# A change to a kernel

A Trainium2 kernel in Tile for eight cores. Each change is traced through the code before it is run; then its result is given, and at the end why.

## The inputs

From the reference program:

~~~python
D_MODEL = 1024
BATCH = 1
SEQ = 1024
DEPTH = 1
CHUNK = 64
D_MIX = D_MODEL
A_HEADS = 8
A_HEAD_DIM = 64
A_WIDTH = A_HEADS * A_HEAD_DIM
IDX_HEADS = 8
IDX_DIM = 32
TOPK_MAX = 256
B_HEADS = 4
B_KEY_DIM = 64
B_VAL_DIM = 128
B_WIDTH = B_HEADS * B_VAL_DIM
B_KEY_WIDTH = B_HEADS * B_KEY_DIM
GATE_RANK = 16
GATE_NORMALIZER = 16.0
N_BUCKETS = 32
MAX_DISTANCE = 128
D_FF = ((8 * D_MODEL + 3 * 256 - 1) // (3 * 256)) * 256
EPS = 1e-6
NEG = -1e30
SPLIT_SIZES = (
    A_WIDTH, A_WIDTH, A_WIDTH,
    IDX_HEADS * IDX_DIM, IDX_DIM, IDX_HEADS,
    B_KEY_WIDTH, B_KEY_WIDTH, B_WIDTH,
    GATE_RANK, B_WIDTH,
)
D_IN = sum(SPLIT_SIZES)
kernel_name = "hymba_dsa_gla_streaming_block"
_drawn_inputs = setup_float32
def setup_float32(seed: int = 0) -> dict:
    key = jax.random.key(0)
    ks = jax.random.split(key, 16)
    f32 = jnp.float32
    nrm = lambda k, shape, s: jax.random.normal(k, shape, f32) * s
    return {
        "x": nrm(ks[0], (BATCH, SEQ, D_MODEL), 1.0),
        "norm_mix": 1.0 + nrm(ks[1], (DEPTH, D_MODEL), 0.02),
        "w_in": nrm(ks[2], (DEPTH, D_MODEL, D_IN), D_MODEL ** -0.5),
        "w_gate_up": nrm(ks[3], (DEPTH, GATE_RANK, B_KEY_WIDTH), GATE_RANK ** -0.5),
        "b_gate": nrm(ks[4], (DEPTH, B_KEY_WIDTH), 0.01),
        "gla_norm": 1.0 + nrm(ks[5], (DEPTH, B_WIDTH), 0.02),
        "w_out": nrm(ks[6], (DEPTH, D_MIX, D_MODEL), D_MIX ** -0.5),
        "rel_bias": nrm(ks[7], (N_BUCKETS, A_HEADS), 0.2),
        "norm_ffn": 1.0 + nrm(ks[8], (DEPTH, D_MODEL), 0.02),
        "w_ffn_gate": nrm(ks[9], (DEPTH, D_MODEL, D_FF), D_MODEL ** -0.5),
        "w_ffn_up": nrm(ks[10], (DEPTH, D_MODEL, D_FF), D_MODEL ** -0.5),
        "w_ffn_down": nrm(ks[11], (DEPTH, D_FF, D_MODEL), D_FF ** -0.5),
        "norm_final": 1.0 + nrm(ks[12], (D_MODEL,), 0.02),
    }
def setup_float32(seed=0):
    import zlib
    import numpy as np
    out = dict(_drawn_inputs(seed))
    spreads = {}
    factors = {'b_gate': 8.0, 'gla_norm': 6.463, 'rel_bias': 4.689, 'norm_ffn': 4.352, 'norm_final': 2.89}
    for name, (base, spread) in spreads.items():
        noise = np.random.default_rng([zlib.crc32(name.encode()), seed]).standard_normal(out[name].shape)
        drawn = base * np.exp(spread * noise) if base else spread * noise
        out[name] = __import__('jax').numpy.asarray(drawn.astype(out[name].dtype))
    for name, factor in factors.items():
        out[name] = (out[name] * factor).astype(out[name].dtype)
    return out
def setup_inputs():
    return {k: jnp.asarray(v).astype(jnp.bfloat16) for k, v in setup_float32(0).items()}
~~~

## The kernel

This version passes the check below. Parts that the changes do not touch are left out, as marked.

~~~python
import math
from contextlib import ExitStack
import ml_dtypes
import numpy as np
import concourse.bass as bass
import concourse.tile as tile
from concourse import mybir
F32 = mybir.dt.float32
BF = mybir.dt.bfloat16
AF = mybir.ActivationFunctionType
ALU = mybir.AluOpType
AX = mybir.AxisListType
PSUM = bass.MemoryType.PSUM
NEG = -1e30
GROUP = [list(range(8))]
EPS = 1e-6
C_QA, C_KA, C_VA, C_QI, C_KI, C_WI, C_QB, C_KB, C_VB, C_GD, C_OG, C_END = (
    0, 512, 1024, 1536, 1792, 1824, 1832, 2088, 2344, 2856, 2872, 3384)
def input_shard_spec():
    return {"x": (None, ("core_a", "core_b", "hbm"), None)}
def _bucket(rel):
    n = np.abs(rel)
    nf = np.maximum(n, 1).astype(np.float32)
    large = 8 + (np.log(nf / np.float32(8)) / np.float32(math.log(16)) * np.float32(8)).astype(np.int32)
    return np.where(rel > 0, 16, 0) + np.where(n < 8, n, np.minimum(large, 15))
NR = 7
def _tables():
# ... lines 28 to 32 left out
    ident = np.eye(128, dtype=np.float32)
# ... lines 34 to 37 left out
    rest = 1.0 - tri
    cf = np.concatenate([tri, tric, rest, np.ones((128, 1))], axis=1).astype(np.float32) * np.float32(-1.0 / 16.0)
    vm = np.zeros((8, 128, 1024), np.float32)
    fl = np.zeros((8, 128, 64), np.float32)
    for r in range(8):
        vm[r, :, : (7 - r) * 128] = NEG
        vm[r, :64, 960:] = NEG
        fl[r, :, :r] = 1.0
        for half in range(2):
            rows = slice(64 * half, 64 * half + 64)
# ... lines 48 to 51 left out
            fl[r, rows, 9] = 1.00001 / n
            fl[r, rows, 10] = -dn * 1.0001
            fl[r, rows, 11] = (up + dn) * 1.0002
            fl[r, rows, 12] = 3e38 if n > 256 else -1e29
        fl[r, :, 16], fl[r, :, 17] = 1.0, -1.0
        for i in range(NR + 1):
            fl[r, :, 18 + 2 * i] = 3.0 ** -(i + 1)
            fl[r, :, 19 + 2 * i] = -2.0 * 3.0 ** -(i + 1)
        fl[r, :, 40:48] = np.arange(8)
    j = np.arange(1024)
    tie = np.stack([-(j // 256) * 256.0, -(j % 256) * 1.0]).astype(np.float32) * np.float32(2.0 ** -60)
    bf = lambda a: a.astype(ml_dtypes.bfloat16)
    return bf(oh), bf(ident), cf, bf(vm), fl, bf(tie)
def kernel(tc, ins, outs):
    nc = tc.nc
# ... lines 67 to 69 left out
    cf_d = nc.inline_tensor(cf_np, name="cf_const")
    vm_d = nc.inline_tensor(vm_np, name="vm_const")
# ... lines 72 to 74 left out
    pid = nc.partition_id()
    V, S, G, T, SP = nc.vector, nc.scalar, nc.gpsimd, nc.tensor, nc.sync
    with ExitStack() as es:
        pool = es.enter_context(tc.tile_pool(name="p", bufs=1))
        wk2 = es.enter_context(tc.tile_pool(name="wk2", bufs=2))
        big = es.enter_context(tc.tile_pool(name="big", bufs=1))
        psa = es.enter_context(tc.tile_pool(name="psa", bufs=2, space=PSUM))
        psb = es.enter_context(tc.tile_pool(name="psb", bufs=4, space=PSUM))
        dram = es.enter_context(tc.tile_pool(name="dr", bufs=1, space=bass.MemoryType.DRAM))
        def sb(shape, dt, name):
            return pool.tile(shape, dt, name=name)
        def pa(name="pa"):
            return psa.tile([128, 1024], F32, name=name, tag="pa")
        def pb(name="pb"):
            return psb.tile([128, 512], F32, name=name, tag="pb")
        def pt(name="pt"):
            return psb.tile([128, 512], F32, name=name, tag="pb")[:].bitcast(BF).rearrange("p (k r) -> p k r", k=8)
# ... lines 92 to 97 left out
        def rt(reg, shape, dt, name, at=None):
            n = 1
            for d in shape[1:]:
                n *= d
            nbytes = (n * (4 if dt == F32 else 2) + 31) // 32 * 32
            if at is not None:
                return big.tile(shape, dt, name=name, offset=at)
            t_ = big.tile(shape, dt, name=name, offset=cur[reg])
            cur[reg] += nbytes
            assert cur[reg] <= lim[reg], (reg, name, cur[reg] - lim[reg])
            return t_
        done = []
        def after(later, earlier):
            tc.add_manual_dep(later.ins, earlier.ins.name, mybir.DependencyInfo(mybir.DependencyClass.Sync, mybir.DependencyReason.DATA), reason="load order")
        def load(out, in_, lag=3):
            d_ = SP.dma_start(out=out, in_=in_)
            if len(done) >= lag + 4:
                after(d_, done[-lag])
            done.append(d_)
            return d_
        woff = [A0]
        def win(c0, c1, name):
            n = c1 - c0
            t_ = big.tile([128, 8, n], BF, name=name, offset=woff[0])
            woff[0] += (8 * n * 2 + 31) // 32 * 32
            return t_, w_in[0, :, c0:c1].rearrange("(k p) c -> p k c", p=128)
# ... lines 124 to 127 left out
        ident = sb([128, 128], BF, "ident")
        load(ident[:], id_d[:, :])
        w_idx, src = win(C_QI, C_QB, "w_idx")
        load(w_idx[:], src)
        w_gd, src = win(C_GD, C_OG, "w_gd")
        load(w_gd[:], src)
        wgu = sb([16, 256], BF, "wgu")
        load(wgu[:], ins["w_gate_up"][0, :, :])
        bgt = sb([1, 256], BF, "bgt")
        load(bgt[:], ins["b_gate"][0:1, :])
        flt = sb([128, 64], F32, "flt")
        SP.dma_start(out=flt[:], in_=fl_d[bass.ds(pid, 1), :, :].rearrange("o p c -> (o p) c"))
        oht = rt("B", [32, 384], BF, "oht")
        load(oht[:], oh_d[:, :])
        rbt = sb([32, 8], BF, "rbt")
        load(rbt[:], ins["rel_bias"][:, :])
        tiet = sb([2, 1024], BF, "tiet")
        load(tiet[:], tie_d[:, :])
        w_b, src = win(C_QB, C_VB, "w_b")
        load(w_b[:], src)
        cft = sb([128, 385], F32, "cft")
        kbuf = rt("C", [128, 15, 4, 128], BF, "kbuf")
        VB0 = cur["C"]
        vbuf = rt("C", [128, 15, 512], BF, "vbuf")
        vwin = rt("C", [128, 8, 512], BF, "vwin")
        kib = rt("C", [128, 15, 128], BF, "kib")
        nb = rt("D", [128, 8, 256], BF, "nb")
        D1 = cur["D"]
        qz = rt("E", [128, 8, 128], BF, "qz")
        gz = rt("B", [128, 2, 4, 128], BF, "gz")
        epsn = sb([128, 2], F32, "epsn")
# ... lines 159 to 164 left out
        V.memset(kib[:, 0:7, :].bitcast(F32), 0.0)
        V.memset(qz[:].bitcast(F32), 0.0)
        G.memset(gz[:].bitcast(F32), 0.0)
        G.memset(kbuf[:, 0:7, :, :].bitcast(F32), 0.0)
        G.memset(vbuf[:, 0:7, :].bitcast(F32), 0.0)
        def rstd_of(ss, n, name):
            ms = sb(list(ss.shape), F32, name + "_ms")
            G.tensor_scalar(out=ms[:], in0=ss, scalar1=1.0 / n, scalar2=EPS, op0=ALU.mult, op1=ALU.add)
            r_ = sb(list(ss.shape), F32, name + "_r")
            G.tensor_tensor(out=r_[:], in0=ms[:], in1=epsn[:, 0:1].to_broadcast(list(ss.shape)), op=ALU.pow)
            return r_
        def scaled_transpose(xg, r_, name, hT):
            dg = sb([128, 128], F32, name + "_dg")
            p1 = pt()
            for k in range(8):
                T.transpose(p1[:, k, :], xg[:, k * 128:(k + 1) * 128], ident[:])
            V.tensor_scalar(out=dg[:], in0=ident[:], scalar1=r_[:, 0:1], scalar2=None, op0=ALU.mult)
            prb = pb()
            T.matmul(prb[:, 0:128], lhsT=onesf[:], rhs=dg[:], start=True, stop=True)
            rb = sb([128, 128], F32, name + "_rb")
            S.copy(out=rb[:], in_=prb[:, 0:128])
            for q in range(2):
                V.tensor_tensor(out=hT[:, q * 4:q * 4 + 4, :], in0=p1[:, q * 4:q * 4 + 4, :], in1=rb[:].unsqueeze(1).to_broadcast([128, 4, 128]), op=ALU.mult)
        sq = rt("B", [128, 1024], BF, "sq")
        ss0 = sb([128, 1], F32, "ss0")
        S.activation(out=sq[:], in_=xt[:], func=AF.Square, accum_out=ss0[:])
        r0 = rstd_of(ss0[:], 1024, "r0")
        xg = rt("B", [128, 1024], BF, "xg")
        V.tensor_tensor(out=xg[:], in0=xt[:], in1=gbc[:], op=ALU.mult)
        hT = rt("B", [128, 8, 128], BF, "hT")
        scaled_transpose(xg, r0, "r0", hT)
        rb8 = rt("B", [32, 8, 128], BF, "rb8")
        G.tensor_copy(out=rb8[:], in_=rbt[:].unsqueeze(2).to_broadcast([32, 8, 128]))
        wki4 = rt("B", [128, 8, 128], BF, "wki4")
        for c in range(4):
            V.tensor_copy(out=wki4[:, :, c * 32:(c + 1) * 32], in_=w_idx[:, :, 256:288])
        pk = pb()
        for k in range(8):
            T.matmul(pk[:, 0:128], lhsT=wki4[:, k, :], rhs=hT[:, k, :], start=(k == 0), stop=(k == 7))
        kis = rt("B", [128, 128], BF, "kis")
        kev = S.copy(out=kis[:], in_=pk[:, 0:128])
        w_vb, src = win(C_VB, C_GD, "w_vb")
        after(load(w_vb[:], src), kev)
        load(cft[:], cf_d[:, :])
        vmt = sb([128, 1024], BF, "vmt")
        SP.dma_start(out=vmt[:], in_=vm_d[bass.ds(pid, 1), :, :].rearrange("o p c -> (o p) c"))
        w_k, src = win(C_KA, C_VA, "w_k")
        load(w_k[:], src)
        w_v, src = win(C_VA, C_QI, "w_v")
        load(w_v[:], src)
        w_q, src = win(C_QA, C_KA, "w_q")
        load(w_q[:], src)
        w_og, src = win(C_OG, C_END, "w_og")
# ... lines 218 to 220 left out
        nfb = sb([128, 1024], BF, "nfb")
        load(nfb[:], ins["norm_ffn"][0, :].partition_broadcast(128))
        with tc.collective(replica_groups=GROUP, shared_outs=[kib[:, 7:15, :]], sems=1) as cc:
            (rs,) = cc.sems
            cc.remote_dma_broadcast_einops(kib[:, 7:15, :], kis[:], remote_sem=rs, repeat="R p f -> S p R f")
            pq = pb()
            for t in range(2):
                for k in range(8):
                    T.matmul(pq[:, t * 128:(t + 1) * 128], lhsT=w_idx[:, k, t * 128:(t + 1) * 128], rhs=hT[:, k, :], start=(k == 0), stop=(k == 7))
            for k in range(8):
                T.matmul(pq[:, 256:264], lhsT=hT[:, k, :], rhs=w_idx[:, k, 288:296], start=(k == 0), stop=(k == 7))
# ... lines 232 to 267 left out
            nbd = dram.tile([128, 8, 384], BF, name="nbd")
            SP.dma_start(out=nbd[:], in_=nbs[:])
            nbv = nbd[:]
            skew = bass.AP(nbv.tensor, nbv.offset + 127, [[8 * 384 - 1, 128], [384, 8], [1, 256]])
            SP.dma_start(out=nb[:], in_=skew)
            pqk = pb()
            for k in range(8):
                T.matmul(pqk[:], lhsT=hT[:, k, :], rhs=w_b[:, k, :], start=(k == 0), stop=(k == 7))
            qb = rt("B", [128, 256], F32, "qb")
            S.mul(out=qb[:], in_=pqk[:, 0:256], mul=0.125)
            kb = rt("B", [128, 256], F32, "kb")
            S.copy(out=kb[:], in_=pqk[:, 256:512])
            cc.wait_inc(rs, 16, acquire=[kib[:, 7:15, :]])
        kwin = rt("B", [128, 8, 128], BF, "kwin")
        V.tensor_copy(out=kwin[:], in_=kib[:, bass.ds(pid, 8), :])
        x_ = pa("x_")
        for c in range(2):
# ... lines 285 to 288 left out
        rsw = sb([128, 16], F32, "rsw")
        def qk_pair(u):
            dst = [pb("pd"), pb("pd")]
            for i in range(2):
                c, t, j = units[u + i]
                js = slice(32 * j, 32 * j + 32)
                kw = kwin[js, c * 4:c * 4 + 4, :].rearrange("p s k -> p (s k)")
                if c == 0:
                    T.matmul(dst[i][:], lhsT=qT[js, t, :], rhs=kw, start=True, stop=True, tile_position=(32 * j, 0))
                else:
                    T.matmul(dst[i][:, 0:448], lhsT=qT[js, t, :], rhs=kw[:, 0:448], start=True, stop=True, tile_position=(32 * j, 0))
                    T.matmul(dst[i][:, 448:512], lhsT=qT2[js, t, :], rhs=kw[:, 448:512], start=True, stop=True, tile_position=(32 * j, 0))
            for i in range(2):
                rls[u + i] = rt("D", [128, 512], BF, f"rl{u + i}", at=D1 + ((u + i) % 8) * 1024)
                if i == 0:
                    S.activation(out=rls[u][:], in_=dst[0][:], func=AF.Relu, accum_out=rsum[:, u:u + 1])
                else:
                    V.tensor_scalar(out=rls[u + 1][:], in0=dst[1][:], scalar1=0.0, scalar2=None, op0=ALU.max, op1=ALU.add, accum_out=rsum[:, u + 1:u + 2])
        def add_pair(u):
            for i in range(2):
                c, t, j = units[u + i]
                T.matmul(x_[:, c * 512:(c + 1) * 512], lhsT=dw[:, 4 * t + j, :], rhs=rls[u + i][:], start=False, stop=(t == 1 and j == 3))
        qk_pair(0)
        for u in range(2, 16, 2):
            qk_pair(u)
            add_pair(u - 2)
        add_pair(14)
        s12 = sb([128, 2], F32, "s12")
        jv = rt("D", [128, 1024], BF, "jv", at=D1 + 8192)
        ja = rt("D", [128, 1024], BF, "ja", at=D1 + 10240)
        S.activation(out=ja[:], in_=x_[:], func=AF.Square, accum_out=s12[:, 1:2])
        xs = rt("E", [128, 1024], F32, "xs")
        V.tensor_tensor(out=xs[:], in0=x_[:], in1=vmt[:], op=ALU.add)
        V.tensor_tensor_reduce(out=rsw[:], in0=rsum[:], in1=wi[:].rearrange("p c t j -> p (c t j)"), op0=ALU.mult, op1=ALU.add, scale=1.0, scalar=0.0, accum_out=s12[:, 0:1])
        me = sb([128, 2], F32, "me")
        sg_ = sb([128, 1], F32, "sg_")
        lo = sb([128, 1], F32, "lo")
        w0 = sb([128, 1], F32, "w0")
        wr = sb([128, NR + 1, 2], F32, "wr")
        tb = sb([128, 2], F32, "tb")
        base = sb([128, 2], F32, "base")
        lo1 = sb([128, 1], F32, "lo1")
        pa_ = sb([128, 1], F32, "pa_")
        pb_ = sb([128, 1], F32, "pb_")
        cA = sb([128, 1], F32, "cA")
        cB = sb([128, 1], F32, "cB")
        V.tensor_tensor(out=me[:], in0=s12[:], in1=flt[:, 8:10], op=ALU.mult)
        V.scalar_tensor_tensor(out=sg_[:], in0=me[:, 0:1], scalar=me[:, 0:1], in1=me[:, 1:2], op0=ALU.mult, op1=ALU.subtract)
        V.tensor_scalar(out=sg_[:], in0=sg_[:], scalar1=-1.0, scalar2=0.0, op0=ALU.mult, op1=ALU.max)
        G.tensor_tensor(out=sg_[:], in0=sg_[:], in1=epsn[:, 1:2], op=ALU.pow)
        V.tensor_scalar(out=w0[:], in0=sg_[:], scalar1=flt[:, 11:12], scalar2=None, op0=ALU.mult)
        V.tensor_scalar(out=wr[:].rearrange("p n c -> p (n c)"), in0=flt[:, 18:18 + 2 * (NR + 1)], scalar1=w0[:, 0:1], scalar2=None, op0=ALU.mult)
        V.scalar_tensor_tensor(out=lo[:], in0=sg_[:], scalar=flt[:, 10:11], in1=me[:, 0:1], op0=ALU.mult, op1=ALU.add)
        V.scalar_tensor_tensor(out=tb[:], in0=flt[:, 16:18], scalar=lo[:, 0:1], in1=wr[:, 0, :], op0=ALU.mult, op1=ALU.add)
        def h_vb():
            pvb = pb()
            for k in range(8):
                T.matmul(pvb[:], lhsT=hT[:, k, :], rhs=w_vb[:, k, :], start=(k == 0), stop=(k == 7))
            S.copy(out=vb[:], in_=pvb[:])
            pc = [pb(), pb()]
            st_["pc"] = pc
            T.matmul(pc[0][:, 0:256], lhsT=cft[:, 256:384], rhs=sp[:], start=True, stop=True)
            T.matmul(pc[0][:, 256:512], lhsT=cft[:, 0:128], rhs=sp[:], start=True, stop=True)
            T.matmul(pc[1][:, 0:256], lhsT=cft[:, 128:256], rhs=sp[:], start=True, stop=True)
            for t in range(2):
                T.matmul(pc[1][:, 256 + t:257 + t], lhsT=sp[:, t * 128:(t + 1) * 128], rhs=cft[:, 384:385], start=True, stop=True)
            S.activation(out=ed[:], in_=pc[0][:, 0:256], func=AF.Exp)
            S.activation(out=dc[:], in_=pc[1][:, 256:258], func=AF.Exp)
            G.tensor_tensor(out=kd[:], in0=kb[:], in1=ed[:], op=ALU.mult)
            G.tensor_copy(out=sts[:, 256:258], in_=dc[:])
            G.tensor_tensor(out=sts[:, 258:260], in0=dc[:], in1=sts[:, 256:258], op=ALU.subtract)
        def h_dec():
            pc = st_["pc"]
            S.activation(out=eb[:], in_=pc[0][:, 256:512], func=AF.Exp)
            pS = pb()
            for h in range(4):
                T.matmul(pS[(h % 2) * 64:(h % 2) * 64 + 64, (h // 2) * 128:(h // 2) * 128 + 128], lhsT=kd[:, h * 64:(h + 1) * 64], rhs=vb[:, h * 128:(h + 1) * 128], start=True, stop=True)
            S.copy(out=sts[:, 0:256], in_=pS[:, 0:256])
        def h_k():
            pc = st_["pc"]
            S.activation(out=ec[:], in_=pc[1][:, 0:256], func=AF.Exp)
            pk2 = pb()
            for t in range(4):
                for k in range(8):
                    T.matmul(pk2[:, t * 128:(t + 1) * 128], lhsT=w_k[:, k, t * 128:(t + 1) * 128], rhs=hT[:, k, :], start=(k == 0), stop=(k == 7))
            S.copy(out=ks[:], in_=pk2[:].rearrange("p (t r) -> p t r", t=4))
        def h_v():
            pc = st_["pc"]
            S.activation(out=en[:], in_=pc[1][:, 0:256], func=AF.Exp, scale=-1.0)
            pv = pb()
            for k in range(8):
                T.matmul(pv[:], lhsT=hT[:, k, :], rhs=w_v[:, k, :], start=(k == 0), stop=(k == 7))
            S.copy(out=vs[:], in_=pv[:])
        def h_q():
            pq2 = pb()
            for t in range(4):
                for k in range(8):
                    T.matmul(pq2[:, t * 128:(t + 1) * 128], lhsT=w_q[:, k, t * 128:(t + 1) * 128], rhs=hT[:, k, :], start=(k == 0), stop=(k == 7))
            for half in range(2):
                S.mul(out=qz[:].rearrange("p (t e) r -> p t e r", e=2)[half * 64:(half + 1) * 64, :, half, :],
                      in_=pq2[half * 64:(half + 1) * 64, :].rearrange("p (t r) -> p t r", t=4), mul=0.125)
            G.tensor_tensor(out=g4[:, 0, :], in0=qb[:], in1=eb[:], op=ALU.mult)
            G.tensor_tensor(out=g4[:, 1, :], in0=qb[:], in1=ec[:], op=ALU.mult)
            G.tensor_tensor(out=g4[:, 2, :], in0=kb[:], in1=en[:], op=ALU.mult)
        def h_og():
            p5 = pt()
            for a in range(3):
# ... lines 396 to 406 left out
        def h_gate():
            pog = pb()
            for k in range(8):
                T.matmul(pog[:], lhsT=hT[:, k, :], rhs=w_og[:, k, :], start=(k == 0), stop=(k == 7))
            S.activation(out=oe[:], in_=pog[:], func=AF.Tanh, scale=0.5)
            S.copy(out=og[:], in_=pog[:])
            G.tensor_tensor(out=og[:], in0=og[:], in1=glg[:], op=ALU.mult)
            G.tensor_scalar(out=oe[:], in0=oe[:], scalar1=0.5, scalar2=0.5, op0=ALU.mult, op1=ALU.add)
            G.tensor_tensor(out=og[:], in0=og[:], in1=oe[:], op=ALU.mult)
        st_ = {}
        vb = sb([128, 512], BF, "vb")
        ed = rt("B", [128, 256], F32, "ed")
        eb = rt("B", [128, 256], F32, "eb")
        ec = rt("B", [128, 256], F32, "ec")
# ... lines 421 to 427 left out
        gk = sb([128, 2, 128], BF, "gk")
        att0 = sb([128, 4, 128], BF, "att0")
        att = sb([128, 4, 128], BF, "att")
        og = sb([128, 512], F32, "og")
        oe = sb([128, 512], F32, "oe")
        str_ = rt("D", [128, 8, 260], BF, "str_", at=D1 + 4096)
        thr = sb([128, 1], F32, "thr")
        def probe(i):
            V.tensor_scalar(out=jv[:], in0=xs[:], scalar1=tb[:, 0:1], scalar2=None, op0=ALU.is_ge, op1=ALU.add, accum_out=cA[:])
            S.activation(out=ja[:], in_=xs[:], func=AF.Sign, bias=tb[:, 1:2], accum_out=cB[:])
        def update(i):
            V.tensor_scalar(out=pa_[:], in0=cA[:], scalar1=255.5, scalar2=wr[:, i, 0:1], op0=ALU.is_ge, op1=ALU.mult)
            V.tensor_add(out=lo1[:], in0=lo[:], in1=pa_[:])
            V.scalar_tensor_tensor(out=base[:], in0=flt[:, 16:18], scalar=lo1[:, 0:1], in1=wr[:, i + 1, :], op0=ALU.mult, op1=ALU.add)
            V.tensor_scalar(out=pb_[:], in0=cB[:], scalar1=-512.5, scalar2=wr[:, i, 0:1], op0=ALU.is_ge, op1=ALU.mult)
            V.scalar_tensor_tensor(out=tb[:], in0=flt[:, 16:18], scalar=pb_[:, 0:1], in1=base[:], op0=ALU.mult, op1=ALU.add)
        def rounds(i, hook):
            probe(i)
            if hook:
                hook()
            if i:
                V.tensor_add(out=lo[:], in0=lo1[:], in1=pb_[:])
            update(i)
        rounds(0, h_vb)
        rounds(1, h_dec)
        rounds(2, h_k)
        rounds(3, h_v)
        with tc.collective(replica_groups=GROUP, shared_outs=[kbuf[:, 7:15, :, :], vbuf[:, 7:15, :], str_[:]], sems=1) as cc:
# ... lines 456 to 461 left out
            rounds(6, h_gate)
            cc.wait_inc(rs, inc, acquire=[kbuf[:, 7:15, :, :], vbuf[:, 7:15, :], str_[:]])
        cur["A"] = A0
        w_o = rt("A", [128, 8, 1024], BF, "w_o")
        load(w_o[:], ins["w_out"][0, :, :].rearrange("(k p) c -> p k c", p=128))
        cnt = sb([128, 1], F32, "cnt")
        V.tensor_add(out=lo[:], in0=lo1[:], in1=pb_[:])
        hi = sb([128, 1], F32, "hi")
        V.scalar_tensor_tensor(out=hi[:], in0=wr[:, NR - 1, 0:1], scalar=1.5, in1=lo[:], op0=ALU.mult, op1=ALU.add)
        V.tensor_scalar(out=jv[:], in0=xs[:], scalar1=hi[:, 0:1], scalar2=None, op0=ALU.is_gt, op1=ALU.add, accum_out=cnt[:])
        t2 = rt("D", [128, 1024], F32, "t2", at=D1)
        V.scalar_tensor_tensor(out=t2[:], in0=jv[:], scalar=2.0 * NEG, in1=xs[:], op0=ALU.mult, op1=ALU.add)
        m8 = sb([128, 8], F32, "m8")
        ix = sb([128, 1], F32, "ix")
        V.tensor_scalar(out=ix[:], in0=cnt[:], scalar1=-1.0, scalar2=255.0, op0=ALU.mult, op1=ALU.add)
        V.tensor_scalar(out=ix[:], in0=ix[:], scalar1=0.0, scalar2=7.0, op0=ALU.max, op1=ALU.min)
        V.max(out=m8[:], in_=t2[:])
        oh8 = sb([128, 8], F32, "oh8")
        V.scalar_tensor_tensor(out=oh8[:], in0=flt[:, 40:48], scalar=ix[:, 0:1], in1=m8[:], op0=ALU.is_equal, op1=ALU.mult)
        V.tensor_reduce(out=thr[:], in_=oh8[:], axis=AX.X, op=ALU.add)
        V.tensor_tensor(out=thr[:], in0=thr[:], in1=flt[:, 12:13], op=ALU.min)
        madd = rt("E", [128, 1024], BF, "madd")
        V.tensor_scalar(out=madd[:], in0=xs[:], scalar1=thr[:, 0:1], scalar2=NEG, op0=ALU.is_lt, op1=ALU.mult)
        dm = sb([128, 8, 2], F32, "dm")
        fb = flt[:, 0:8].unsqueeze(2).to_broadcast([128, 8, 2])
        G.tensor_scalar(out=dm[:], in0=str_[:, :, 256:258], scalar1=-1.0, scalar2=None, op0=ALU.add)
        G.tensor_tensor(out=dm[:], in0=dm[:], in1=str_[:, :, 258:260], op=ALU.add)
        G.tensor_tensor(out=dm[:], in0=dm[:], in1=fb, op=ALU.mult)
        G.tensor_scalar(out=dm[:], in0=dm[:], scalar1=1.0, scalar2=None, op0=ALU.add)
# ... lines 491 to 506 left out
        S.copy(out=stb[:], in_=pst_[:, 0:256].rearrange("p (t v) -> p t v", t=2))
# ... lines 508 to 517 left out
        for h in range(4):
            S.activation(out=obs[:, h * 128:(h + 1) * 128], in_=pob[:, h * 128:(h + 1) * 128], func=AF.Copy, scale=orr[:, h:h + 1])
        G.tensor_tensor(out=oab[:, 512:1024], in0=obs[:], in1=og[:], op=ALU.mult)
        G.tensor_copy(out=vwin[:], in_=vbuf[:, bass.ds(pid, 8), :])
        den = sb([128, 8], F32, "den")
        mx = sb([128, 8], F32, "mx")
        oT = sb([128, 8, 128], BF, "oT")
        po, pm = pb("po"), [pb("pm"), pb("pm")]
        pp = pt()
        def out_proj(k0):
            for k in range(k0, k0 + 4):
                T.transpose(pp[:, k % 4, :], oab[:, k * 128:(k + 1) * 128], ident[:])
            S.copy(out=oT[:, k0:k0 + 4, :], in_=pp[:, 0:4, :])
            for c in range(2):
                if k0:
                    T.matmul(pm[c][:], lhsT=ident[:], rhs=xt[:, c * 512:(c + 1) * 512], start=True, stop=False)
                for k in range(k0, k0 + 4):
                    T.matmul(pm[c][:], lhsT=oT[:, k, :], rhs=w_o[:, k, c * 512:(c + 1) * 512], start=False, stop=(k == 3))
        for h in range(8):
            t = h // 2
            ps = pa()
            for c in range(2):
                T.matmul(ps[:, c * 512:(c + 1) * 512], lhsT=qz[:, h, :], rhs=kbuf[:, bass.ds(pid + 4 * c, 4), t, :], start=True, stop=(c == 0))
            T.matmul(ps[:, 768:1024], lhsT=ident[:], rhs=nb[:, h, :], start=False, stop=True)
            V.tensor_tensor_reduce(out=ps[:], in0=ps[:], in1=madd[:], op0=ALU.add, op1=ALU.min, scale=-1.0, scalar=3e38, accum_out=mx[:, h:h + 1])
            pr = rt("C", [128, 1024], BF, f"pr{h}", at=VB0 + 8192 + (h % 2) * 2048)
            S.activation(out=pr[:], in_=ps[:], func=AF.Exp, bias=mx[:, h:h + 1], scale=-1.0, accum_out=den[:, h:h + 1])
            for s in range(8):
                T.transpose(pp[:, s, :], pr[:, s * 128:(s + 1) * 128], ident[:])
            prT = wk2.tile([128, 8, 128], BF, name="prT")
            if h in (2, 4, 7):
                V.tensor_copy(out=prT[:], in_=pp[:])
            else:
                S.copy(out=prT[:], in_=pp[:])
            for s in range(8):
                T.matmul(po[:, h * 64:(h + 1) * 64], lhsT=prT[:, s, :], rhs=vwin[:, s, h * 64:(h + 1) * 64], start=(s == 0), stop=(s == 7))
            if h == 2:
                out_proj(4)
        rden = sb([128, 8], F32, "rden")
        V.reciprocal(out=rden[:], in_=den[:])
        V.tensor_tensor(out=oab[:, 0:512].rearrange("p (h d) -> p h d", h=8), in0=po[:].rearrange("p (h d) -> p h d", h=8),
                        in1=rden[:].unsqueeze(2).to_broadcast([128, 8, 64]), op=ALU.mult)
# ... lines 560 to 568 left out
        G.tensor_tensor(out=ss1[:, 0:1], in0=ss1[:, 0:1], in1=ss1[:, 1:2], op=ALU.add)
        r1 = rstd_of(ss1[:, 0:1], 1024, "r1")
        h2T = rt("D", [128, 8, 128], BF, "h2T")
        scaled_transpose(h2, r1, "r1", h2T)
        for c in range(2):
            S.copy(out=x1[:, c * 512:(c + 1) * 512], in_=pm[c][:])
        wgt, wut, wdt = [], [], []
        cur["B"] = B0
        cur["E"] = D0 + 19456
        last = rt("E", [128, 8, 512], BF, "last")
        for c in range(11):
            if c < 4:
                g_ = rt("A", [128, 8, 256], BF, f"wg{c}")
                u_ = rt("A", [128, 8, 256], BF, f"wu{c}")
            elif c < 10:
                g_ = rt("B", [128, 8, 256], BF, f"wg{c}")
                u_ = rt("B", [128, 8, 256], BF, f"wu{c}")
            else:
                g_, u_ = last[:, :, 0:256], last[:, :, 256:512]
            load(g_[:], ins["w_ffn_gate"][0, :, c * 256:(c + 1) * 256].rearrange("(k p) c -> p k c", p=128))
            load(u_[:], ins["w_ffn_up"][0, :, c * 256:(c + 1) * 256].rearrange("(k p) c -> p k c", p=128))
            wgt.append(g_)
            wut.append(u_)
        for c in range(11):
            d_ = big.tile([128, 2, 1024], BF, name=f"wd{c}", offset=C0 + c * 4096)
            load(d_[:], ins["w_ffn_down"][0, c * 256:(c + 1) * 256, :].rearrange("(k p) c -> p k c", p=128))
            wdt.append(d_)
        aT = rt("D", [128, 22, 128], BF, "aT")
        for c in range(11):
            pg = pb()
            pu = pb()
            for f in range(2):
                for k in range(8):
                    T.matmul(pg[:, f * 128:(f + 1) * 128], lhsT=wgt[c][:, k, f * 128:(f + 1) * 128], rhs=h2T[:, k, :], start=(k == 0), stop=(k == 7))
            for f in range(2):
                for k in range(8):
                    T.matmul(pu[:, f * 128:(f + 1) * 128], lhsT=wut[c][:, k, f * 128:(f + 1) * 128], rhs=h2T[:, k, :], start=(k == 0), stop=(k == 7))
            sg = wk2.tile([128, 256], F32, name="sg")
            S.activation(out=sg[:], in_=pg[:, 0:256], func=AF.Silu)
            V.tensor_tensor(out=aT[:, 2 * c:2 * c + 2, :].rearrange("p f r -> p (f r)"), in0=pu[:, 0:256], in1=sg[:], op=ALU.mult)
        py = pa()
        for f in range(22):
            for c in range(2):
                T.matmul(py[:, c * 512:(c + 1) * 512], lhsT=aT[:, f, :], rhs=wdt[f // 2][:, f % 2, c * 512:(c + 1) * 512], start=(f == 0), stop=(f == 21))
        cur["A"] = A0
        ya = rt("A", [128, 8, 1024], BF, "ya")
# ... lines 615 to 618 left out
        V.tensor_tensor(out=x2[:], in0=py[:], in1=x1[:], op=ALU.add)
        ss2 = sb([128, 1], F32, "ss2")
        S.activation(out=vmt[:], in_=x2[:], func=AF.Square, accum_out=ss2[:])
        r2 = rstd_of(ss2[:], 1024, "r2")
        V.scalar_tensor_tensor(out=ym[:], in0=x2[:], scalar=r2[:, 0:1], in1=nlb[:], op0=ALU.mult, op1=ALU.mult)
        with tc.collective(replica_groups=GROUP, shared_outs=[ya[:]], sems=1) as cc:
            (rs,) = cc.sems
            cc.remote_dma_broadcast_einops(ya[:], ym[:], remote_sem=rs, repeat="R p f -> S p R f")
            cc.wait_inc(rs, 16, acquire=[ya[:]])
        SP.dma_start(out=outs[0][0, :, :].rearrange("(r p) f -> p r f", r=8), in_=ya[:])
~~~

## The check

Each version is built for the chip and then run in the instruction-level simulator with its race detector on. The run must end, and the outputs must be finite and agree with the reference within bounds. A version can fail by a data race, a semaphore race, a deadlock, NaN or inf, wrong values, a read of memory that it has not written, or a refusal by the build. The simulator fills memory that was never written with NaN and refuses most reads of bytes that still belong to an earlier tile. Tile gives a tile its slot at its first write; tiles of one tag take their slots in the order in which the code first writes them, while other ready work may be reordered; a deadlock over slots is found when the kernel is built. The race detector takes semaphore waits and drains, with what follows from them, as order. Queue order serves between TensorE's matmuls and transposes, except in the row-tile case below; on another engine it does not order a compute instruction's write after an earlier compute instruction's read, whatever the distance. It also counts as data races, when nothing orders them, two engines on one PSUM bank and 32-partition quadrant, reads included; two matmuls from different row tiles of one tiling mode into one bank and quadrant; and two Pool instructions in which different Q7 cores both read or both write the same 16 partitions, the cores being counted from each operand's start partition. A wait on an engine's compute instruction covers its earlier compute instructions. Most reads of SBUF or PSUM bytes last written under another tensor's name are refused, padding included.

## Change 1, to the kernel above

~~~diff
--- before.py
+++ after.py
@@ -38,7 +38,7 @@
     rest = 1.0 - tri
     cf = np.concatenate([tri, tric, rest, np.ones((128, 1))], axis=1).astype(np.float32) * np.float32(-1.0 / 16.0)
     vm = np.zeros((8, 128, 1024), np.float32)
-    fl = np.zeros((8, 128, 64), np.float32)
+    fl = np.zeros((8, 128, 88), np.float32)
     for r in range(8):
         vm[r, :, : (7 - r) * 128] = NEG
         vm[r, :64, 960:] = NEG
@@ -54,10 +54,10 @@
             fl[r, rows, 11] = (up + dn) * 1.0002
             fl[r, rows, 12] = 3e38 if n > 256 else -1e29
         fl[r, :, 16], fl[r, :, 17] = 1.0, -1.0
-        for i in range(NR + 1):
-            fl[r, :, 18 + 2 * i] = 3.0 ** -(i + 1)
-            fl[r, :, 19 + 2 * i] = -2.0 * 3.0 ** -(i + 1)
-        fl[r, :, 40:48] = np.arange(8)
+        w = 3.0 ** -np.arange(1, NR + 2)
+        step = np.stack([w, -2.0 * w], 1)
+        fl[r, :, 24:24 + 2 * (3 * NR + 1)] = np.concatenate([step, np.stack([w, -w], 1)[:NR], step[1:] - step[:-1]]).reshape(-1)
+        fl[r, :, 80:88] = np.arange(8)
     j = np.arange(1024)
     tie = np.stack([-(j // 256) * 256.0, -(j % 256) * 1.0]).astype(np.float32) * np.float32(2.0 ** -60)
     bf = lambda a: a.astype(ml_dtypes.bfloat16)
@@ -81,6 +81,8 @@
         psa = es.enter_context(tc.tile_pool(name="psa", bufs=2, space=PSUM))
         psb = es.enter_context(tc.tile_pool(name="psb", bufs=4, space=PSUM))
         dram = es.enter_context(tc.tile_pool(name="dr", bufs=1, space=bass.MemoryType.DRAM))
+        E_ = mybir.EngineType
+        es.enter_context(tc.manual_schedule(engines={E_.PE, E_.Activation, E_.DVE, E_.Pool, E_.SP}))
         def sb(shape, dt, name):
             return pool.tile(shape, dt, name=name)
         def pa(name="pa"):
@@ -135,7 +137,7 @@
         load(wgu[:], ins["w_gate_up"][0, :, :])
         bgt = sb([1, 256], BF, "bgt")
         load(bgt[:], ins["b_gate"][0:1, :])
-        flt = sb([128, 64], F32, "flt")
+        flt = sb([128, 88], F32, "flt")
         SP.dma_start(out=flt[:], in_=fl_d[bass.ds(pid, 1), :, :].rearrange("o p c -> (o p) c"))
         oht = rt("B", [32, 384], BF, "oht")
         load(oht[:], oh_d[:, :])
@@ -143,13 +145,15 @@
         load(rbt[:], ins["rel_bias"][:, :])
         tiet = sb([2, 1024], BF, "tiet")
         load(tiet[:], tie_d[:, :])
-        w_b, src = win(C_QB, C_VB, "w_b")
-        load(w_b[:], src)
+        vmt = sb([128, 1024], BF, "vmt")
+        SP.dma_start(out=vmt[:], in_=vm_d[bass.ds(pid, 1), :, :].rearrange("o p c -> (o p) c"))
         cft = sb([128, 385], F32, "cft")
+        load(cft[:], cf_d[:, :])
+        w_b, src_b = win(C_QB, C_VB, "w_b")
+        load(w_b[:, 0:4, :], src_b[:, 0:4, :])
         kbuf = rt("C", [128, 15, 4, 128], BF, "kbuf")
         VB0 = cur["C"]
         vbuf = rt("C", [128, 15, 512], BF, "vbuf")
-        vwin = rt("C", [128, 8, 512], BF, "vwin")
         kib = rt("C", [128, 15, 128], BF, "kib")
         nb = rt("D", [128, 8, 256], BF, "nb")
         D1 = cur["D"]
@@ -165,32 +169,29 @@
         V.memset(kib[:, 0:7, :].bitcast(F32), 0.0)
         V.memset(qz[:].bitcast(F32), 0.0)
         G.memset(gz[:].bitcast(F32), 0.0)
-        G.memset(kbuf[:, 0:7, :, :].bitcast(F32), 0.0)
-        G.memset(vbuf[:, 0:7, :].bitcast(F32), 0.0)
         def rstd_of(ss, n, name):
-            ms = sb(list(ss.shape), F32, name + "_ms")
-            G.tensor_scalar(out=ms[:], in0=ss, scalar1=1.0 / n, scalar2=EPS, op0=ALU.mult, op1=ALU.add)
             r_ = sb(list(ss.shape), F32, name + "_r")
-            G.tensor_tensor(out=r_[:], in0=ms[:], in1=epsn[:, 0:1].to_broadcast(list(ss.shape)), op=ALU.pow)
+            V.tensor_scalar(out=r_[:], in0=ss, scalar1=n * EPS, scalar2=None, op0=ALU.add)
+            G.tensor_tensor(out=r_[:], in0=r_[:], in1=epsn[:, 0:1].to_broadcast(list(ss.shape)), op=ALU.pow)
             return r_
         def scaled_transpose(xg, r_, name, hT):
             dg = sb([128, 128], F32, name + "_dg")
             p1 = pt()
             for k in range(8):
                 T.transpose(p1[:, k, :], xg[:, k * 128:(k + 1) * 128], ident[:])
-            V.tensor_scalar(out=dg[:], in0=ident[:], scalar1=r_[:, 0:1], scalar2=None, op0=ALU.mult)
+            V.tensor_scalar(out=dg[:], in0=ident[:], scalar1=r_[:, 0:1], scalar2=32.0, op0=ALU.mult, op1=ALU.mult)
             prb = pb()
             T.matmul(prb[:, 0:128], lhsT=onesf[:], rhs=dg[:], start=True, stop=True)
             rb = sb([128, 128], F32, name + "_rb")
             S.copy(out=rb[:], in_=prb[:, 0:128])
-            for q in range(2):
-                V.tensor_tensor(out=hT[:, q * 4:q * 4 + 4, :], in0=p1[:, q * 4:q * 4 + 4, :], in1=rb[:].unsqueeze(1).to_broadcast([128, 4, 128]), op=ALU.mult)
+            for q in range(4):
+                V.tensor_tensor(out=hT[:, q * 2:q * 2 + 2, :], in0=p1[:, q * 2:q * 2 + 2, :], in1=rb[:].unsqueeze(1).to_broadcast([128, 2, 128]), op=ALU.mult)
         sq = rt("B", [128, 1024], BF, "sq")
         ss0 = sb([128, 1], F32, "ss0")
         S.activation(out=sq[:], in_=xt[:], func=AF.Square, accum_out=ss0[:])
-        r0 = rstd_of(ss0[:], 1024, "r0")
         xg = rt("B", [128, 1024], BF, "xg")
         V.tensor_tensor(out=xg[:], in0=xt[:], in1=gbc[:], op=ALU.mult)
+        r0 = rstd_of(ss0[:], 1024, "r0")
         hT = rt("B", [128, 8, 128], BF, "hT")
         scaled_transpose(xg, r0, "r0", hT)
         rb8 = rt("B", [32, 8, 128], BF, "rb8")
@@ -203,11 +204,9 @@
             T.matmul(pk[:, 0:128], lhsT=wki4[:, k, :], rhs=hT[:, k, :], start=(k == 0), stop=(k == 7))
         kis = rt("B", [128, 128], BF, "kis")
         kev = S.copy(out=kis[:], in_=pk[:, 0:128])
+        after(load(w_b[:, 4:8, :], src_b[:, 4:8, :]), kev)
         w_vb, src = win(C_VB, C_GD, "w_vb")
-        after(load(w_vb[:], src), kev)
-        load(cft[:], cf_d[:, :])
-        vmt = sb([128, 1024], BF, "vmt")
-        SP.dma_start(out=vmt[:], in_=vm_d[bass.ds(pid, 1), :, :].rearrange("o p c -> (o p) c"))
+        load(w_vb[:], src)
         w_k, src = win(C_KA, C_VA, "w_k")
         load(w_k[:], src)
         w_v, src = win(C_VA, C_QI, "w_v")
@@ -223,6 +222,8 @@
         with tc.collective(replica_groups=GROUP, shared_outs=[kib[:, 7:15, :]], sems=1) as cc:
             (rs,) = cc.sems
             cc.remote_dma_broadcast_einops(kib[:, 7:15, :], kis[:], remote_sem=rs, repeat="R p f -> S p R f")
+            G.memset(kbuf[:, 0:7, :, :].bitcast(F32), 0.0)
+            G.memset(vbuf[:, 0:7, :].bitcast(F32), 0.0)
             pq = pb()
             for t in range(2):
                 for k in range(8):
@@ -270,13 +271,6 @@
             nbv = nbd[:]
             skew = bass.AP(nbv.tensor, nbv.offset + 127, [[8 * 384 - 1, 128], [384, 8], [1, 256]])
             SP.dma_start(out=nb[:], in_=skew)
-            pqk = pb()
-            for k in range(8):
-                T.matmul(pqk[:], lhsT=hT[:, k, :], rhs=w_b[:, k, :], start=(k == 0), stop=(k == 7))
-            qb = rt("B", [128, 256], F32, "qb")
-            S.mul(out=qb[:], in_=pqk[:, 0:256], mul=0.125)
-            kb = rt("B", [128, 256], F32, "kb")
-            S.copy(out=kb[:], in_=pqk[:, 256:512])
             cc.wait_inc(rs, 16, acquire=[kib[:, 7:15, :]])
         kwin = rt("B", [128, 8, 128], BF, "kwin")
         V.tensor_copy(out=kwin[:], in_=kib[:, bass.ds(pid, 8), :])
@@ -309,13 +303,14 @@
                 c, t, j = units[u + i]
                 T.matmul(x_[:, c * 512:(c + 1) * 512], lhsT=dw[:, 4 * t + j, :], rhs=rls[u + i][:], start=False, stop=(t == 1 and j == 3))
         qk_pair(0)
-        for u in range(2, 16, 2):
-            qk_pair(u)
-            add_pair(u - 2)
-        add_pair(14)
+        qk_pair(2)
+        for u in range(0, 16, 2):
+            if u + 4 < 16:
+                qk_pair(u + 4)
+            add_pair(u)
         s12 = sb([128, 2], F32, "s12")
-        jv = rt("D", [128, 1024], BF, "jv", at=D1 + 8192)
-        ja = rt("D", [128, 1024], BF, "ja", at=D1 + 10240)
+        jv = rt("D", [128, 1024], BF, "jv", at=D1 + 8320)
+        ja = rt("D", [128, 1024], BF, "ja", at=D1 + 10368)
         S.activation(out=ja[:], in_=x_[:], func=AF.Square, accum_out=s12[:, 1:2])
         xs = rt("E", [128, 1024], F32, "xs")
         V.tensor_tensor(out=xs[:], in0=x_[:], in1=vmt[:], op=ALU.add)
@@ -324,10 +319,11 @@
         sg_ = sb([128, 1], F32, "sg_")
         lo = sb([128, 1], F32, "lo")
         w0 = sb([128, 1], F32, "w0")
-        wr = sb([128, NR + 1, 2], F32, "wr")
+        wrr = sb([128, 3 * NR + 1, 2], F32, "wrr")
+        wr = wrr[:, 0:NR + 1, :]
+        ws = wrr[:, NR + 1:2 * NR + 1, :]
+        wd = wrr[:, 2 * NR + 1:3 * NR + 1, :]
         tb = sb([128, 2], F32, "tb")
-        base = sb([128, 2], F32, "base")
-        lo1 = sb([128, 1], F32, "lo1")
         pa_ = sb([128, 1], F32, "pa_")
         pb_ = sb([128, 1], F32, "pb_")
         cA = sb([128, 1], F32, "cA")
@@ -337,10 +333,15 @@
         V.tensor_scalar(out=sg_[:], in0=sg_[:], scalar1=-1.0, scalar2=0.0, op0=ALU.mult, op1=ALU.max)
         G.tensor_tensor(out=sg_[:], in0=sg_[:], in1=epsn[:, 1:2], op=ALU.pow)
         V.tensor_scalar(out=w0[:], in0=sg_[:], scalar1=flt[:, 11:12], scalar2=None, op0=ALU.mult)
-        V.tensor_scalar(out=wr[:].rearrange("p n c -> p (n c)"), in0=flt[:, 18:18 + 2 * (NR + 1)], scalar1=w0[:, 0:1], scalar2=None, op0=ALU.mult)
+        V.tensor_scalar(out=wrr[:].rearrange("p n c -> p (n c)"), in0=flt[:, 24:24 + 2 * (3 * NR + 1)], scalar1=w0[:, 0:1], scalar2=None, op0=ALU.mult)
         V.scalar_tensor_tensor(out=lo[:], in0=sg_[:], scalar=flt[:, 10:11], in1=me[:, 0:1], op0=ALU.mult, op1=ALU.add)
         V.scalar_tensor_tensor(out=tb[:], in0=flt[:, 16:18], scalar=lo[:, 0:1], in1=wr[:, 0, :], op0=ALU.mult, op1=ALU.add)
         def h_vb():
+            pqk = pb()
+            for k in range(8):
+                T.matmul(pqk[:], lhsT=hT[:, k, :], rhs=w_b[:, k, :], start=(k == 0), stop=(k == 7))
+            S.mul(out=qb[:], in_=pqk[:, 0:256], mul=0.125)
+            S.copy(out=kb[:], in_=pqk[:, 256:512])
             pvb = pb()
             for k in range(8):
                 T.matmul(pvb[:], lhsT=hT[:, k, :], rhs=w_vb[:, k, :], start=(k == 0), stop=(k == 7))
@@ -411,9 +412,11 @@
             S.activation(out=oe[:], in_=pog[:], func=AF.Tanh, scale=0.5)
             S.copy(out=og[:], in_=pog[:])
             G.tensor_tensor(out=og[:], in0=og[:], in1=glg[:], op=ALU.mult)
-            G.tensor_scalar(out=oe[:], in0=oe[:], scalar1=0.5, scalar2=0.5, op0=ALU.mult, op1=ALU.add)
+            G.tensor_scalar(out=oe[:], in0=oe[:], scalar1=0.5 * math.sqrt(128.0), scalar2=0.5 * math.sqrt(128.0), op0=ALU.mult, op1=ALU.add)
             G.tensor_tensor(out=og[:], in0=og[:], in1=oe[:], op=ALU.mult)
         st_ = {}
+        qb = rt("B", [128, 256], F32, "qb")
+        kb = rt("B", [128, 256], F32, "kb")
         vb = sb([128, 512], BF, "vb")
         ed = rt("B", [128, 256], F32, "ed")
         eb = rt("B", [128, 256], F32, "eb")
@@ -428,26 +431,22 @@
         gk = sb([128, 2, 128], BF, "gk")
         att0 = sb([128, 4, 128], BF, "att0")
         att = sb([128, 4, 128], BF, "att")
-        og = sb([128, 512], F32, "og")
-        oe = sb([128, 512], F32, "oe")
+        og = rt("C", [128, 512], F32, "og")
+        oe = rt("C", [128, 512], F32, "oe")
         str_ = rt("D", [128, 8, 260], BF, "str_", at=D1 + 4096)
         thr = sb([128, 1], F32, "thr")
         def probe(i):
             V.tensor_scalar(out=jv[:], in0=xs[:], scalar1=tb[:, 0:1], scalar2=None, op0=ALU.is_ge, op1=ALU.add, accum_out=cA[:])
             S.activation(out=ja[:], in_=xs[:], func=AF.Sign, bias=tb[:, 1:2], accum_out=cB[:])
-        def update(i):
-            V.tensor_scalar(out=pa_[:], in0=cA[:], scalar1=255.5, scalar2=wr[:, i, 0:1], op0=ALU.is_ge, op1=ALU.mult)
-            V.tensor_add(out=lo1[:], in0=lo[:], in1=pa_[:])
-            V.scalar_tensor_tensor(out=base[:], in0=flt[:, 16:18], scalar=lo1[:, 0:1], in1=wr[:, i + 1, :], op0=ALU.mult, op1=ALU.add)
-            V.tensor_scalar(out=pb_[:], in0=cB[:], scalar1=-512.5, scalar2=wr[:, i, 0:1], op0=ALU.is_ge, op1=ALU.mult)
-            V.scalar_tensor_tensor(out=tb[:], in0=flt[:, 16:18], scalar=pb_[:, 0:1], in1=base[:], op0=ALU.mult, op1=ALU.add)
+        base = [sb([128, 2], F32, f"base{i}") for i in range(2)]
         def rounds(i, hook):
             probe(i)
+            G.tensor_tensor(out=base[i % 2][:], in0=tb[:], in1=wd[:, i, :], op=ALU.add)
             if hook:
                 hook()
-            if i:
-                V.tensor_add(out=lo[:], in0=lo1[:], in1=pb_[:])
-            update(i)
+            V.tensor_scalar(out=pa_[:], in0=cA[:], scalar1=255.5, scalar2=None, op0=ALU.is_ge)
+            V.scalar_tensor_tensor(out=pb_[:], in0=cB[:], scalar=-512.5, in1=pa_[:], op0=ALU.is_ge, op1=ALU.add)
+            V.scalar_tensor_tensor(out=tb[:], in0=ws[:, i, :], scalar=pb_[:, 0:1], in1=base[i % 2][:], op0=ALU.mult, op1=ALU.add)
         rounds(0, h_vb)
         rounds(1, h_dec)
         rounds(2, h_k)
@@ -465,9 +464,8 @@
         w_o = rt("A", [128, 8, 1024], BF, "w_o")
         load(w_o[:], ins["w_out"][0, :, :].rearrange("(k p) c -> p k c", p=128))
         cnt = sb([128, 1], F32, "cnt")
-        V.tensor_add(out=lo[:], in0=lo1[:], in1=pb_[:])
         hi = sb([128, 1], F32, "hi")
-        V.scalar_tensor_tensor(out=hi[:], in0=wr[:, NR - 1, 0:1], scalar=1.5, in1=lo[:], op0=ALU.mult, op1=ALU.add)
+        V.scalar_tensor_tensor(out=hi[:], in0=wr[:, NR, 0:1], scalar=3.5, in1=tb[:, 0:1], op0=ALU.mult, op1=ALU.add)
         V.tensor_scalar(out=jv[:], in0=xs[:], scalar1=hi[:, 0:1], scalar2=None, op0=ALU.is_gt, op1=ALU.add, accum_out=cnt[:])
         t2 = rt("D", [128, 1024], F32, "t2", at=D1)
         V.scalar_tensor_tensor(out=t2[:], in0=jv[:], scalar=2.0 * NEG, in1=xs[:], op0=ALU.mult, op1=ALU.add)
@@ -477,7 +475,7 @@
         V.tensor_scalar(out=ix[:], in0=ix[:], scalar1=0.0, scalar2=7.0, op0=ALU.max, op1=ALU.min)
         V.max(out=m8[:], in_=t2[:])
         oh8 = sb([128, 8], F32, "oh8")
-        V.scalar_tensor_tensor(out=oh8[:], in0=flt[:, 40:48], scalar=ix[:, 0:1], in1=m8[:], op0=ALU.is_equal, op1=ALU.mult)
+        V.scalar_tensor_tensor(out=oh8[:], in0=flt[:, 80:88], scalar=ix[:, 0:1], in1=m8[:], op0=ALU.is_equal, op1=ALU.mult)
         V.tensor_reduce(out=thr[:], in_=oh8[:], axis=AX.X, op=ALU.add)
         V.tensor_tensor(out=thr[:], in0=thr[:], in1=flt[:, 12:13], op=ALU.min)
         madd = rt("E", [128, 1024], BF, "madd")
@@ -518,7 +516,6 @@
         for h in range(4):
             S.activation(out=obs[:, h * 128:(h + 1) * 128], in_=pob[:, h * 128:(h + 1) * 128], func=AF.Copy, scale=orr[:, h:h + 1])
         G.tensor_tensor(out=oab[:, 512:1024], in0=obs[:], in1=og[:], op=ALU.mult)
-        G.tensor_copy(out=vwin[:], in_=vbuf[:, bass.ds(pid, 8), :])
         den = sb([128, 8], F32, "den")
         mx = sb([128, 8], F32, "mx")
         oT = sb([128, 8, 128], BF, "oT")
@@ -540,7 +537,7 @@
                 T.matmul(ps[:, c * 512:(c + 1) * 512], lhsT=qz[:, h, :], rhs=kbuf[:, bass.ds(pid + 4 * c, 4), t, :], start=True, stop=(c == 0))
             T.matmul(ps[:, 768:1024], lhsT=ident[:], rhs=nb[:, h, :], start=False, stop=True)
             V.tensor_tensor_reduce(out=ps[:], in0=ps[:], in1=madd[:], op0=ALU.add, op1=ALU.min, scale=-1.0, scalar=3e38, accum_out=mx[:, h:h + 1])
-            pr = rt("C", [128, 1024], BF, f"pr{h}", at=VB0 + 8192 + (h % 2) * 2048)
+            pr = rt("C", [128, 1024], BF, f"pr{h}", at=D1 + (h % 2) * 2048)
             S.activation(out=pr[:], in_=ps[:], func=AF.Exp, bias=mx[:, h:h + 1], scale=-1.0, accum_out=den[:, h:h + 1])
             for s in range(8):
                 T.transpose(pp[:, s, :], pr[:, s * 128:(s + 1) * 128], ident[:])
@@ -550,7 +547,7 @@
             else:
                 S.copy(out=prT[:], in_=pp[:])
             for s in range(8):
-                T.matmul(po[:, h * 64:(h + 1) * 64], lhsT=prT[:, s, :], rhs=vwin[:, s, h * 64:(h + 1) * 64], start=(s == 0), stop=(s == 7))
+                T.matmul(po[:, h * 64:(h + 1) * 64], lhsT=prT[:, s, :], rhs=vbuf[:, bass.ds(pid + s, 1), h * 64:(h + 1) * 64], start=(s == 0), stop=(s == 7))
             if h == 2:
                 out_proj(4)
         rden = sb([128, 8], F32, "rden")
@@ -572,43 +569,39 @@
         scaled_transpose(h2, r1, "r1", h2T)
         for c in range(2):
             S.copy(out=x1[:, c * 512:(c + 1) * 512], in_=pm[c][:])
-        wgt, wut, wdt = [], [], []
+        gut, wdt = [], []
         cur["B"] = B0
         cur["E"] = D0 + 19456
-        last = rt("E", [128, 8, 512], BF, "last")
         for c in range(11):
-            if c < 4:
-                g_ = rt("A", [128, 8, 256], BF, f"wg{c}")
-                u_ = rt("A", [128, 8, 256], BF, f"wu{c}")
-            elif c < 10:
-                g_ = rt("B", [128, 8, 256], BF, f"wg{c}")
-                u_ = rt("B", [128, 8, 256], BF, f"wu{c}")
-            else:
-                g_, u_ = last[:, :, 0:256], last[:, :, 256:512]
-            load(g_[:], ins["w_ffn_gate"][0, :, c * 256:(c + 1) * 256].rearrange("(k p) c -> p k c", p=128))
-            load(u_[:], ins["w_ffn_up"][0, :, c * 256:(c + 1) * 256].rearrange("(k p) c -> p k c", p=128))
-            wgt.append(g_)
-            wut.append(u_)
+            w_ = rt("A" if c < 4 else "B" if c < 10 else "E", [128, 8, 512], BF, f"gu{c}")
+            load(w_[:, :, 0:256], ins["w_ffn_gate"][0, :, c * 256:(c + 1) * 256].rearrange("(k p) c -> p k c", p=128))
+            load(w_[:, :, 256:512], ins["w_ffn_up"][0, :, c * 256:(c + 1) * 256].rearrange("(k p) c -> p k c", p=128))
+            gut.append(w_)
         for c in range(11):
             d_ = big.tile([128, 2, 1024], BF, name=f"wd{c}", offset=C0 + c * 4096)
             load(d_[:], ins["w_ffn_down"][0, c * 256:(c + 1) * 256, :].rearrange("(k p) c -> p k c", p=128))
             wdt.append(d_)
         aT = rt("D", [128, 22, 128], BF, "aT")
+        acts = [None] * 11
+        def flip(c):
+            p8 = pt()
+            for f in range(2):
+                T.transpose(p8[:, f, :], acts[c][:, f * 128:(f + 1) * 128], ident[:])
+            S.copy(out=aT[:, 2 * c:2 * c + 2, :], in_=p8[:, 0:2, :])
         for c in range(11):
             pg = pb()
-            pu = pb()
-            for f in range(2):
-                for k in range(8):
-                    T.matmul(pg[:, f * 128:(f + 1) * 128], lhsT=wgt[c][:, k, f * 128:(f + 1) * 128], rhs=h2T[:, k, :], start=(k == 0), stop=(k == 7))
-            for f in range(2):
-                for k in range(8):
-                    T.matmul(pu[:, f * 128:(f + 1) * 128], lhsT=wut[c][:, k, f * 128:(f + 1) * 128], rhs=h2T[:, k, :], start=(k == 0), stop=(k == 7))
+            for k in range(8):
+                T.matmul(pg[:], lhsT=h2T[:, k, :], rhs=gut[c][:, k, :], start=(k == 0), stop=(k == 7))
+            if c:
+                flip(c - 1)
             sg = wk2.tile([128, 256], F32, name="sg")
             S.activation(out=sg[:], in_=pg[:, 0:256], func=AF.Silu)
-            V.tensor_tensor(out=aT[:, 2 * c:2 * c + 2, :].rearrange("p f r -> p (f r)"), in0=pu[:, 0:256], in1=sg[:], op=ALU.mult)
+            acts[c] = wk2.tile([128, 256], BF, name="act")
+            V.tensor_tensor(out=acts[c][:], in0=pg[:, 256:512], in1=sg[:], op=ALU.mult)
+        flip(10)
         py = pa()
-        for f in range(22):
-            for c in range(2):
+        for c in range(2):
+            for f in range(22):
                 T.matmul(py[:, c * 512:(c + 1) * 512], lhsT=aT[:, f, :], rhs=wdt[f // 2][:, f % 2, c * 512:(c + 1) * 512], start=(f == 0), stop=(f == 21))
         cur["A"] = A0
         ya = rt("A", [128, 8, 1024], BF, "ya")
@@ -620,6 +613,7 @@
         ss2 = sb([128, 1], F32, "ss2")
         S.activation(out=vmt[:], in_=x2[:], func=AF.Square, accum_out=ss2[:])
         r2 = rstd_of(ss2[:], 1024, "r2")
+        V.tensor_scalar(out=r2[:], in0=r2[:], scalar1=32.0, scalar2=None, op0=ALU.mult)
         V.scalar_tensor_tensor(out=ym[:], in0=x2[:], scalar=r2[:, 0:1], in1=nlb[:], op0=ALU.mult, op1=ALU.mult)
         with tc.collective(replica_groups=GROUP, shared_outs=[ya[:]], sems=1) as cc:
             (rs,) = cc.sems
~~~

### Trace

1. Hunks in order.
 - `_tables`: `fl` widens to 88 columns; the step table goes to 24:68 and `arange(8)` to 80:88.
 - `manual_schedule` is entered for PE, Activation, DVE, Pool and SP.
 - `vmt` and `cft` load earlier; `w_b` loads in two halves, the second after `kev`.
 - `vwin` goes, so `kib` moves down in region C.
 - The `kbuf` and `vbuf` memsets move into the first collective.
 - `rstd_of` drops 1/n; factors 32 and sqrt(128) appear elsewhere. `hT` is written in four pieces.
 - `pqk`, `qb` and `kb` move into `h_vb`. The `qk_pair` loop runs two pairs ahead.
 - `jv` and `ja` move up 128 bytes. The search uses `wrr`, `ws`, `wd` and two `base` tiles.
 - `og` and `oe` move to C. `pr` moves to D1. Heads read `vbuf` directly.
 - The FFN uses 512-wide weights, `acts`, `flip`; `py` loops `c` outside. `r2` gets 32.

2. Table shape. `step` has 8 rows, the `(w, -w)` part 7 and the differences 7: 22 rows, 44 values. `24 + 2 * (3 * NR + 1)` is 68, below 80. `wrr` is `[128, 22, 2]` and its rearranged form has 44 columns. The slices are 0:8, 8:15 and 15:22. Shapes agree.

3. Does the search still compute the same thresholds? Initially `tb` = (lo + w1, -lo - 2 w1), writing w1 for row 0. Round 0 forms `base` = `tb` + (step[1] - step[0]) = (lo + w2, -lo - 2 w2). `pb_` is the number of passed tests, 0 to 2, and `tb` = (w1, -w1) * `pb_` + `base`, so lo advances by `pb_` times w1. The old code added `pa_` and `pb_`, each w1 or 0: the same advance. Round 3 uses rows 3 and 4 likewise. Round 6 leaves `tb[:, 0:1]` = lo + w8. The old `hi` was lo + 1.5 w7 = lo + 4.5 w8; the new is `tb` + 3.5 w8, also lo + 4.5 w8. Only fp32 rounding differs.

4. Are `tb` and `base` ordered between engines? G reads `tb` beside V's and S's probe: reads against reads. V writes `tb` after reading `base[i % 2]`, so G's read has finished. In round 2 G rewrites `base[0]` after reading the `tb` that V made from the old one, so the write follows that read. Tile draws these dependencies from tile access.

5. Normalisation. The result is (ss + n·EPS)^-0.5, assuming `epsn[:, 0:1]` holds the exponent the old code used; that equals the old rstd over sqrt(n). For n = 1024 the factor is 32: `scaled_transpose` has `scalar2=32.0` for r0 and r1, and `r2` is multiplied by 32. For the gated heads the factor belongs to n = 128; `oe` becomes sigmoid times sqrt(128), multiplying `og` and then `obs`, which `orr` scales. The line creating `orr` is left out; the head width 128 agrees with the factor.

6. Does program order on five engines close a cycle? Data edges point forward, so only a slot released by a later instruction could. The `pb` tag has four slots. `qk_pair(0)` and `qk_pair(2)` fill four; `qk_pair(4)` waits for the Relu and max reads of pair 0, issued earlier. `h_vb` takes `pqk`, `pvb` and two `pc`; `pS` needs the slot of `pqk`, freed by the two S reads. In the heads `pp`, `po` and two `pm` fill four, with `ps` under `pa`. In the second `scaled_transpose`, `p1` and `prb` take the slots of `po` and `pp`, whose readers are earlier; `pm` holds two until `x1`. No printed point needs a fifth.

7. SP order. The second `w_b` load waits for `kev`, stalling the SP queue. `kev` needs `w_idx`, `ident` and `hT`, whose printed loads precede it. The first reader of `w_b[:, 4:8, :]` is `h_vb`, much later. No cycle.

8. `rls` reuse. Pair 8 takes offsets 0 and 1024 at trip u = 4; `add_pair(0)` ran at trip 0. Pair 14 replaces pair 6 at u = 10, after `add_pair(6)` at u = 6. In PSUM each bank gets a new row tile only after a reader of the old one, so no two row tiles meet unordered.

9. Bytes in D. `str_` is 8·260·2 = 4160 bytes, D1+4096 to D1+8256. `jv` at D1+8320 begins beyond it, where the old D1+8192 lay inside; this removes an overlap. `ja` now ends at D1+12416 instead of D1+12288. The lines that set the region borders are left out, so the extra 128 bytes cannot be judged further.

10. `pr` at D1 or D1+2048 ends at D1+4096, below `str_`. It covers `t2`, whose last reader is `V.max`; `madd` comes from that through `thr`, and `ps` reads `madd` before the Exp writes `pr0`. `pr2` follows the transposes of `pr0`. `h2T` and `aT` come after all heads.

11. C: `kbuf` 15360, `vbuf` 15360, `kib` 3840, `og` and `oe` 2048 each, 38656 in all, against 42752 before (other unseen tiles unchanged). `pr` no longer lies inside `vbuf`, which the heads now need live. Blocks 0:7 come from the memset and 7:15 from the collective; `pid + s` spans 0 to 14. The operand `[128, 1, 64]` has 64 columns, matching the output. Later `wd` loads overwrite C only after these readers.

12. Are the moved memsets late for a reader? `kbuf` and `vbuf` are first read in the head matmuls, after the second collective. The Pool engine writes them in SBUF, which is legal.

13. FFN. `pg` is 512 fp32, one 2 KiB bank, one group over k = 0..7. S reads columns 0:256; V reads 256:512 of the same bank, which the Trainium skill's PSUM page calls a collision if simultaneous. V also reads `sg`, S's output, so it follows S. `flip` transposes bf16 into a bf16 view: legal by the same page, 128 contiguous elements, even and aligned. Only `p8[:, 0:2, :]` is read. `aT` row 2c+f matches `wdt[c]` row f.

14. `acts`: two slots. `acts[2]` needs the slot of `acts[0]`, read by `flip(0)` at trip 1; `acts[10]` needs that of `acts[8]`, read at trip 9. `flip(10)` closes the set before `py`. Both `py` groups start at f = 0, in separate banks.

15. `qb` and `kb` are created before `rounds(0, h_vb)`; S writes them before `kd` and `g4` read them. `vmt` and `cft` keep their names and readers.

16. No printed line yields a fault. The riskiest access is `pr` at D1, closed by `thr` and `madd`, which place every `t2` read before the first Exp; the remaining doubt is unseen region borders. The forecast is a pass.

Verdict before the run: it passes the check (chance of passing: 80 in 100).

### Result

The version passed the check.

## Why change 1 passed

A near version deadlocked:

~~~text
concourse.bass_interp.DeadlockException: Deadlock detected!
Tile str__462 (needed by I-576, InstRemoteDMABroadcastHostgenTriggerAnt from kernel.py::453) is waiting for a slot of tag 'offset=156672 bytes=4160 bufs=1 align_bytes=32' of pool 'big' (bufs=1); live tiles on the bytes of that tag's free slots: jv_420.
Tile gu3_1043 (needed by I-1044, InstDMACopy from kernel.py::115) is waiting for a slot of tag 'offset=40960 bytes=8192 bufs=1 align_bytes=32' of pool 'big' (bufs=1); live tiles on the bytes of that tag's free slots: w_og_218.
If tiles on the same bytes must be live at the same time, give one of them other bytes, for example with offset= or a larger ring window.
[cut]
~~~

From that version to this one (the hunks that bear on the fault; 2 others are left out):

~~~diff
--- before.py
+++ after.py
@@ -309,6 +310,6 @@
             add_pair(u)
         s12 = sb([128, 2], F32, "s12")
-        jv = rt("D", [128, 1024], BF, "jv", at=D1 + 8192)
-        ja = rt("D", [128, 1024], BF, "ja", at=D1 + 10240)
+        jv = rt("D", [128, 1024], BF, "jv", at=D1 + 8320)
+        ja = rt("D", [128, 1024], BF, "ja", at=D1 + 10368)
         S.activation(out=ja[:], in_=x_[:], func=AF.Square, accum_out=s12[:, 1:2])
         xs = rt("E", [128, 1024], F32, "xs")
~~~

The easiest place to break was the D region, where `jv` and `str_` share a neighbourhood and `probe` keeps `jv` live through the search. `str_` is `[128, 8, 260]` in BF: 8 · 260 · 2 = 4160 bytes, so from `at=D1 + 4096` it ends at D1 + 8256. With `at=D1 + 8320`, `jv` begins 64 bytes beyond that end, and `ja` at D1 + 10368 follows `jv`'s 2048 bytes exactly.

The near version had `jv` at D1 + 8192, so 64 bytes overlapped. Its message shows this: `str__462`, 4160 bytes at offset 156672, waits for a slot while `jv_420` is live on those bytes. `jv` is still written by `rounds(6, h_gate)` inside the collective and read for `t2` after it, so I-576, which needs `str_`'s slot and is issued earlier in the now fixed program order, could not get it. The `gu3_1043` wait on `w_og_218` is likely a consequence: `h_gate`, which reads `w_og`, comes later in the blocked order.

The passing kernel had the same overlap with the old offset; there the engines were not under `manual_schedule`. That this alone protected it is likely, not run. Two other hunks between the two versions are not printed; the printed part of the message names only the tiles above.

The trace in hindsight. The forecast was right. Step 9 decided it: it added `str_` to D1 + 8256 and noted that the new `jv` offset "removes an overlap", which the near version's message confirms as the deadlock. It treated this as bytes only; step 6, which asked about cycles, looked only at PSUM slots. Step 3 is false in "`tb` = (w1, -w1) * `pb_` + `base`, so lo advances by `pb_` times w1" only if `ws` differed, and `np.stack([w, -w], 1)` supports it, so it stands. Step 4 is loose: the `tb` that G reads in round 2 was made from `base[1]` in round 1, and V wrote it after its round 0 read of `base[0]`, so the order that the step concludes holds. Steps 5, 9 and 11 left doubts on unprinted lines (`epsn`, `orr`, region borders); the pass settles them for the simulator, not for the chip.

To carry over. When a kernel moves to a fixed program order, add up in bytes every pair of tiles placed by hand offsets, and check that no tile's first write comes before the last use of a tile written earlier on its bytes.
